# A change to a kernel

A Trainium2 kernel in raw Bass. Each change is traced through the code before it is run; then its result is given, and at the end why.

## The inputs

From the reference program:

~~~python
D_MODEL = 1024
BATCH = 1
SEQ = 1024
DEPTH = 1
GLA_HEADS = 4
GLA_KEY_DIM = D_MODEL // 2
GLA_VALUE_DIM = D_MODEL
GLA_HEAD_K = GLA_KEY_DIM // GLA_HEADS
GLA_HEAD_V = GLA_VALUE_DIM // GLA_HEADS
GATE_RANK = 16
GATE_NORMALIZER = 16.0
CHUNK = 64
POOL_GROUPS = 4
POOL_WIDTH = D_MODEL // 2
POOL_GROUP_W = POOL_WIDTH // POOL_GROUPS
POOL_OUT_GROUP_W = D_MODEL // POOL_GROUPS
POOL_WINDOWS = (2, 4, 8, 16)
N_BRANCHES = 2
D_FF = -(-8 * D_MODEL // (3 * 256)) * 256
IN_WIDTH = 2 * GLA_KEY_DIM + 2 * GLA_VALUE_DIM + 2 * GATE_RANK + POOL_WIDTH + N_BRANCHES * D_MODEL
EPS = 1e-6
ML_HEADS = 4
ML_QK = 64
ML_V = 128
ML_CONV = 4
ML_CHUNK = 64
MLA_HEADS = 8
MLA_NOPE = 64
MLA_ROPE = 32
MLA_V = 64
MLA_Q_RANK = 256
MLA_KV_RANK = 128
ROPE_THETA = 10000.0
Q_BLOCK = 128
D_FF_2 = 4 * D_MODEL
ML_WIDTH = ML_HEADS * ML_V
MLA_WIDTH = MLA_HEADS * MLA_V
MIX_WIDTH = ML_WIDTH + MLA_WIDTH
QK_COLS = 2 * ML_HEADS * ML_QK
GATE_COLS = 2 * ML_HEADS
_drawn_inputs = setup_inputs
def setup_inputs(seed=0):
    out = dict(first_inputs(seed))
    for name, value in second_inputs(seed + 1).items():
        if name != "x":
            out[name + "_2"] = value
    return out
def setup_inputs(seed=0):
    import zlib
    import numpy as np
    out = dict(_drawn_inputs(seed))
    spreads = {}
    factors = {'b_decay_fwd': 3.6,
     'b_decay_bwd': 3.493,
     'conv_b_2': 23.009,
     'q_norm_2': 6.955,
     'kv_norm_2': 4.3,
     'ml_head_norm_2': 8.0}
    for name, (base, spread) in spreads.items():
        noise = np.random.default_rng([zlib.crc32(name.encode()), seed]).standard_normal(out[name].shape)
        drawn = base * np.exp(spread * noise) if base else spread * noise
        out[name] = jnp.asarray(drawn.astype(out[name].dtype))
    for name, factor in factors.items():
        out[name] = (out[name] * factor).astype(out[name].dtype)
    return out
~~~

## The kernel

This version passes the check below. Parts that the changes do not touch are left out, as marked.

~~~python
import itertools
from contextlib import ExitStack
import concourse.bass as bass
from concourse import mybir
ALU = mybir.AluOpType
ACT = mybir.ActivationFunctionType
AX = mybir.AxisListType
F32 = mybir.dt.float32
F32R = mybir.dt.float32r
I32 = mybir.dt.int32
BF16 = mybir.dt.bfloat16
P = 128
D = 1024
T = 1024
KT = D // P
HALF = 512
EPS = 1e-6
# ... lines 18 to 21 left out
BIG = 3.0e38
# ... lines 23 to 39 left out
U_QKV = U_IN2 + N_IN2
U_WO2 = U_QKV + 16
# ... lines 42 to 92 left out
    for first, versions, at, free in ((0, (1, 2, 3), [order.index(r) for r in range(7)], 7),
                                      (P2, (4, 5, 6, 7), [5, 1, 2, 0, 4, 3, 6], 7)):
# ... lines 95 to 116 left out
class Step:
    def __init__(self, c, s=0, i=0):
        self.c, self.s, self.i = c, s, i
    def __add__(self, k):
        return Step(self.c + k, self.s, self.i)
    def times(self, m, plus=0):
        v = self.c * m + plus
        return self.i * (self.s * m) + v if self.s else v
    @property
    def par(self):
        return self.c % 2
    def nth(self, plus=0):
        v = self.c // 2 + 1 + plus
        return self.i * (self.s // 2) + v if self.s else v
    def landed(self):
        return self.i * (8 * self.s) + LANDED[self.c] if self.s else LANDED[self.c]
SEMS = ("p_norm pt_out w_hi w_split unit_done sq_done sq_added norm_sum norm_mean rstd_ready hi_ready lo_ready "
        "consts_ready vec_loaded vec_t xt_tr cols_ready xt_ev x_spilled gla_loaded "
        "qk_loaded v_loaded r_loaded wup_zero z_ready vt_ready sc_ready kdt_ready kv_ready "
        "o_ready o_sum o_stored z_log vtok_ready e_ready sc_fwd kdtok_ready osq_ready r_silu o_rstd o_hi "
        "rmask_ready z_min la_ready b_step dec_ready qk_weighted sc_tile state_step o_norm o_gate "
        "o_lo wpool_loaded u_loaded yb_ready gates_sig merged_hi pool_consts pool_step "
        "pooled_ready merged_lo yb_scaled merged_ready g_again h_times y_made fin_done "
        "mla_loaded latent_hi rope_sin kr_copied vh_tok p_ready mixa_hi ang_step "
        "latent_lo cs_moved lat_loaded side_sq lat_sum lat_mean lat_rstd lat_normed q_copied q_a q_rope rs_inv mixa_lo s_stat "
        "vh_t s_ready pt_ready pv_ready gates_loaded conv_loaded mv_loaded om_loaded "
        "f_log mq_stored  qk_back w_summed num_copied den_ready hsq_sum conv_silu mv_tok om_sig st_exp h_sq h_rstd mixm_hi ml_consts w_ready "
        "m_step g_step conv_step st_w h_step mixm_lo am_t mv_t st_ready ho_ready "
        "y_scaled x_added out_t out_ev x3_turned x3_out").split()
PAIRED = ("x_loaded o_back gab_loaded  r_stored stored unit_out w_landed x_back x1_spilled").split()
LATER = {"sw_sum": ("z_log", 24), "sw_hi": ("e_ready", 32), "sw_lo": ("state_step", 56),
         "s_product": ("kv_ready", 16), "s_first": ("kdtok_ready", 8), "s_post": ("qk_weighted", 32),
         "s_pre": ("b_step", 24), "b_hi": ("vtok_ready", 8), "b_lo": ("la_ready", 8), "t_made": ("dec_ready", 8),
# ... lines 150 to 156 stand in the diff
OPERANDS = (("r_loaded", 64), ("v_loaded", 64), ("qk_loaded", 128), ("o_stored", 96), ("u_loaded", 64),
            ("gla_loaded", 48), ("wpool_loaded", 16))
ROWS_LATER = (("conv_loaded", 16), ("mla_loaded", 32))
# ... lines 160 to 165 left out
def two_block_kernel(nc, A, out):
    ctx = ExitStack()
    def dram(name, shape):
        return nc.dram_tensor(name, shape, F32, kind="Internal").ap()
# ... lines 170 to 192 left out
    with ctx:
        def sb(name, shape, dt=F32, c=ctx):
            return c.enter_context(nc.sbuf_tensor(name, shape, dt))
        S = {n: ctx.enter_context(nc.semaphore(n)) for n in SEMS}
# ... lines 197 to 202 left out
        def count(name, *v):
            if name in ("op_landed", "x1_back"):
                return S[name][v[0]], (OPERANDS if name == "op_landed" else X1_BACK)[v[0]][1] + v[1]
            if len(v) == 2:
                return S[name][v[0]], LATER_PAIRED[name][1][v[0]] + v[1]
            return S[name], LATER[name][1] + v[0]
# ... lines 209 to 215 left out
        PS = [ctx.enter_context(nc.psum_tensor(f"ps{i}", [P, T], F32)) for i in range(4)]
        acc = sb("acc", [P, KT, T])
        raw = sb("w_raw", [P, 2, KT * P])
        whi = sb("w_hi_t", [P, 2, KT * P], F32R)
        wlo = sb("w_lo_t", [P, 2, KT * P], F32R)
# ... lines 221 to 223 left out
        ident = sb("ident", [P, P])
        ones = sb("ones", [P, P])
        maskb = sb("maskb", [P, P])
        negm = sb("negm", [P, P])
        cols = sb("cols", [P, NVEC])
        small = sb("small", [P, 64])
# ... lines 230 to 264 left out
        with ExitStack() as s:
            kT = sb("kT", [P, 8, T], F32, s)
            Vt = sb("Vt", [P, C, 8, 64], F32, s)
            x4 = sb("x4", [P, 4, T], F32, s)
# ... lines 269 to 280 left out
        def at(name, shape, kb, dt=F32):
            return nc.alloc_sbuf_tensor_at(name, shape, dt, offset=LEFT + int(kb * KB))
        LEFT = 16512
        R0 = 75.5
        ophi = [at(f"op_hi{r}", [P, 4, HALF], R0 + 16 * r, F32R) for r in range(8)]
        oplo = [at(f"op_lo{r}", [P, 4, HALF], R0 + 16 * r + 8, F32R) for r in range(8)]
        fresh = [at(f"op_raw{r}", [P, 4, HALF], R0 + 16 * r + 8) for r in range(8)]
        ophi3 = [at(f"op3_hi{r}", [P, 3, HALF], R0 + 16 * r, F32R) for r in range(8)]
        oplo3 = [at(f"op3_lo{r}", [P, 3, HALF], R0 + 16 * r + 6, F32R) for r in range(8)]
        fresh3 = [at(f"op3_raw{r}", [P, 3, HALF], R0 + 16 * r + 6) for r in range(8)]
        first_block = at("first_block", [P, 4, HALF], R0 + 112)
        s4_first, p6_first = at("sw_sum4", [P, 4 * P], R0 + 98), at("s_p6", [P, HALF], R0 + 112)
# ... lines 293 to 296 left out
        sums_at = {0: (68, R0 + 122, R0 + 120), 1: (R0 + 112, R0 + 114, R0 + 116),
                   P2: (R0 + 120, R0 + 122, R0 + 124), None: (64, 66, 68)}
        wsums_ = {q: [at(f"sw_sum{q}_{i}", [P, 4 * P], kb) for i, kb in enumerate(kbs)] for q, kbs in sums_at.items()}
        first_, u2a, u2b, u3_ = [at(f"s_{n}", [P, HALF], kb) for n, kb in
                                 (("p0", R0 + 128), ("u2", R0 + 130), ("u2_of_1", R0 + 118), ("u3", 70))]
# ... lines 302 to 304 left out
        sqa, sqb_, ssqA, ssqB = [at(n, [P, T], R0 + kb) for n, kb in
                                 (("sq_a", 32), ("sq_b", 36), ("sq_sum_a", 40), ("sq_sum_b", 28))]
        raw_in2, whi_in2, wlo_in2 = (at("w_raw_in2", [P, KT * P], R0 + 12), at("w_hi_in2", [P, KT * P], R0 + 60, F32R),
                                     at("w_lo_in2", [P, KT * P], R0 + 44, F32R))
        g1hi, g1lo = at("g1hi", [P, KT, T], R0 + 64, F32R), at("g1lo", [P, KT, T], R0 + 96, F32R)
        negg = emcol[:, 0:KT]
        sqe, ssqe = at("sq_end", [P, 2, T], R0), at("sq_sum_end", [P, T], R0 + 8)
# ... lines 312 to 317 stand in the diff
        O_ORDER = (0, 1, 2, 3, 4, 6, 7, 5)
        gq, gk, gv, gr = acc[:, 0, :], acc[:, 1, :], acc[:, 2:4, :], acc[:, 4:6, :]
        rmask, bm = acc[:, 6, :], acc[:, 7, :]
        lrT = ssq[0:32, :]
        block = ctx.enter_context(nc.Block())
        def load_unit(sp, u, src, nk=KT, parts=None):
            if u.c >= 2:
                sp.wait_ge(S["w_split"], u.times(1, -1))
            dst = raw[:, u.par, 0:nk * P].rearrange("p (k c) -> p k c", k=nk)
            for (a, b, s_) in parts or [(0, P, src)]:
                sp.dma_start(dst[:, :, a:b], s_).then_inc(S["w_landed"][u.par], 16)
        def head_unit(h, i):
            nk = 2 - i
            return Step(U_QKV + 2 * h + i), nk, slice(h % 4 * 2 * P, (h % 4 * 2 + nk) * P)
        def load_head(sp, h, i, parts):
            u, nk, s = head_unit(h, i)
            if h != 1:
                sp.wait_ge(S["w_split"], u.times(1, -3 if h else -1))
            dst = raw[:, u.par, s].rearrange("p (k c) -> p k c", k=nk)
            for (a, b, s_) in parts:
                sp.dma_start(dst[:, :, a:b], s_).then_inc(S[ODD_HEADS[i][0]] if h % 2 else S["w_landed"][u.par], 16)
        def split_head(pool, h, i):
            u, nk, s = head_unit(h, i)
            r, hi, lo = raw[:, u.par, s], whi[:, u.par, s], wlo[:, u.par, s]
# ... lines 342 to 344 left out
            else:
                pool.wait_ge(S["w_landed"][u.par], u.landed())
            if h in (0, 4):
                pool.wait_ge(S["unit_done"], u.times(1, -1))
            pool.tensor_tensor(hi, r, ones[:, 0:1].to_broadcast([P, nk * P]), ALU.mult).then_inc(S["w_hi"], 1)
            pool.wait_ge(S["w_hi"], u.times(1, 1))
            pool.tensor_tensor(lo, r, hi.bitcast(F32), ALU.subtract).then_inc(S["w_split"], 1)
# ... lines 352 to 354 left out
        def split_unit(pool, u, nk=KT, pieces=1):
            n = nk * P // pieces
            pool.wait_ge(S["w_landed"][u.par], u.landed())
            if u.c >= 2:
                pool.wait_ge(S["unit_done"], u.times(1, -1))
            cuts = [slice(i * n, (i + 1) * n) for i in range(pieces)]
            for s in cuts:
                ins = pool.tensor_tensor(whi[:, u.par, s], raw[:, u.par, s], ones[:, 0:1].to_broadcast([P, n]), ALU.mult)
            ins.then_inc(S["w_hi"], 1)
            pool.wait_ge(S["w_hi"], u.times(1, 1))
            for s in cuts:
                ins = pool.tensor_tensor(wlo[:, u.par, s], raw[:, u.par, s], whi[:, u.par, s].bitcast(F32), ALU.subtract)
            ins.then_inc(S["w_split"], 1)
        def split_hi(act, u):
            act.wait_ge(S["w_landed"][u.par], u.landed())
            act.wait_ge(S["unit_done"], u.times(1, -1))
            act.activation(whi[:, u.par, :], raw[:, u.par, :], ACT.Copy).then_inc(S["w_hi"], 1)
        def split_lo(pool, u):
            pool.wait_ge(S["w_hi"], u.times(1, 1))
            pool.tensor_tensor(wlo[:, u.par, :], raw[:, u.par, :], whi[:, u.par, :].bitcast(F32), ALU.subtract)\
                .then_inc(S["w_split"], 1)
        def mm_unit(pe, u, xhi, xlo, nk=KT, wait_k=None, pair=None, to=None, ks=None, w=None, begin=True, end=True,
                    halves=(0, 1), back=-1):
            pe.wait_ge(S["w_split"], u.times(1, 1))
# ... lines 379 to 395 left out
            if end:
                mm.then_inc(S["unit_done"], 1)
# ... lines 398 to 434 left out
        def norm_mean(dve, name, nk, ps=2):
# ... lines 436 to 440 left out
            dve.reciprocal(tok(0), tok(0)).then_inc(S["norm_mean"], 1)
# ... lines 442 to 448 left out
        def scale_hi(act, k, src, g, hi):
            act.activation(hi[:, k, :], src, ACT.Copy, scale=g).then_inc(S["hi_ready"], 1)
# ... lines 451 to 475 left out
        def store_dve(dve, u, first, before, pair=None):
            dve.wait_ge(S["unit_done"], u.times(1, 1))
# ... lines 478 to 493 left out
        def start_pool(pool):
            pool.memset(ident[:, :], 0.0).then_inc(S["consts_ready"], 1)
            pool.memset(ones[:, :], 1.0).then_inc(S["consts_ready"], 1)
            pool.memset(maskb[:, :], 1.0).then_inc(S["consts_ready"], 1)
            pool.memset(negm[:, :], 0.0).then_inc(S["consts_ready"], 1)
            pool.wait_ge(S["consts_ready"], 4)
            pool.affine_select(out=ident[:, :], in_=ident[:, :], compare_op=ALU.not_equal, fill=1.0, base=0,
                               pattern=[[-1, P]], channel_multiplier=1).then_inc(S["consts_ready"], 1)
            pool.affine_select(out=maskb[:, :], in_=maskb[:, :], compare_op=ALU.is_gt, fill=0.0, base=0,
                               pattern=[[-1, P]], channel_multiplier=1).then_inc(S["consts_ready"], 1)
            pool.affine_select(out=negm[:, :], in_=negm[:, :], compare_op=ALU.is_ge, fill=-BIG, base=0,
                               pattern=[[-1, P]], channel_multiplier=1).then_inc(S["consts_ready"], 1)
# ... lines 506 to 518 left out
        def start_pe(pe):
            pe.wait_ge(S["consts_ready"], N_CONST)
            for h in range(2):
                if h == 1:
                    pe.wait_ge(S["vec_loaded"], 16 * len(VEC_ROWS))
                    pe.transpose(PS[2][:, 0:NVEC], vrow[0:NVEC, :], ident[0:NVEC, 0:NVEC]).then_inc(S["vec_t"], 1)
                pe.wait_ge(S["x_loaded"][h], 16)
                for k in range(KT):
# ... lines 527 to 530 left out
                    for c in range(4):
                        tr = pe.transpose(bank[:, c * P:(c + 1) * P],
                                          xin[:, 4 * h + c, k * P:(k + 1) * P], ident[:, :])
                    tr.then_inc(S["xt_tr"], 1)
# ... lines 535 to 647 left out
        def gla_pe(pe):
# ... lines 649 to 659 left out
            def turn_v(h):
# ... lines 661 to 663 left out
                for half in range(2):
# ... lines 665 to 669 left out
                    for c in range(4):
                        for e in range(2):
                            tr = pe.transpose(PS[2 + half][:, c * 256 + e * P:c * 256 + (e + 1) * P],
                                              gv[:, e, (4 * half + c) * P:(4 * half + c + 1) * P], ident[:, :])
                    tr.then_inc(S["vt_ready"], 1)
# ... lines 675 to 686 left out
            def turn_k(h, d):
# ... lines 688 to 692 left out
                for c in range(C):
                    tr = pe.transpose(PS[2][:, c * P:(c + 1) * P], kd[:, c * P:(c + 1) * P], ident[:, :])
                tr.then_inc(S["kdt_ready"], 1)
# ... lines 696 to 718 left out
            def square_sum(h):
# ... lines 720 to 723 left out
                sum_tokens(pe, 3, [mn]).then_inc(S["o_sum"], 1)
            def spread_norm(h):
                pe.wait_ge(S["o_norm"], 4 * h + 4)
                spread_tokens(pe, 3, mn).then_inc(S["o_sum"], 1)
# ... lines 728 to 768 left out
        def gla_act(act):
# ... lines 770 to 774 left out
            def gate_log(h, d):
                n = 2 * h + d
                bias = col("b_decay_bwd" if d else "b_decay_fwd", h)
# ... lines 778 to 835 left out
        def gla_dve(dve):
# ... lines 837 to 868 left out
            for h in range(GH):
                for d in range(2):
# ... lines 871 to 920 left out
                    for i in range(C - 1):
# ... lines 922 to 926 left out
                        if i == 0:
                            ins = dve.tensor_copy(St[:, d, od[1], :], kv)
                        else:
                            dve.wait_ge(S["state_step"], (C - 1) * n + i)
                            ins = dve.scalar_tensor_tensor(
# ... lines 932 to 1039 left out
        def merge_dve(dve):
# ... lines 1041 to 1047 left out
            def pool(g):
# ... lines 1049 to 1066 left out
                for n, (t, count) in enumerate(edges):
                    ins = dve.scalar_tensor_tensor(out=pooled[:, t:t + 1], in0=pooled[:, t:t + 1],
# ... lines 1069 to 1169 left out
        def add_dve(dve, u, j, ps):
            dve.wait_ge(S["unit_done"], u.times(1, 1))
# ... lines 1172 to 1230 left out
        def t34_lo(dve, i, k):
            r, what = ((2, "T3"), (5, "T4"))[i]
            dve.wait_ge(*count("t_hi", 8 + 4 * i + k + 1))
            dve.wait_ge(*count("t_made", made(what, k)))
            dve.tensor_tensor(lo_of(0, r)[:, k, :], fresh_of(0, r)[:, k, :], hi_of(0, r)[:, k, :].bitcast(F32),
                              ALU.subtract).then_inc(S["t_lo"], 1)
        def t34_hi(act, i, k):
            r, what = ((2, "T3"), (5, "T4"))[i]
            act.wait_ge(*count("t_made", made(what, k)))
# ... lines 1240 to 1361 left out
        def gate_post(dve, p, what):
# ... lines 1363 to 1369 left out
            dve.wait_ge(*count("s_post", posted(p, what)))
# ... lines 1371 to 1375 left out
        def up_post(dve, p, what):
# ... lines 1377 to 1384 left out
            dve.wait_ge(*count("s_post", posted(p, what)))
# ... lines 1386 to 1393 left out
        def mean1_dve(dve):
# ... lines 1395 to 1398 left out
            dve.reciprocal(tok(0), tok(0)).then_inc(S["norm_mean"], 1)
# ... lines 1400 to 1480 left out
        def fin_hi(act, n):
# ... lines 1482 to 1484 left out
            act.activation(g1hi[:, k, :], acc[:, k, :], ACT.Copy, scale=gg[:, k:k + 1]).then_inc(S["hi_ready"], 1)
# ... lines 1486 to 1514 left out
        def in2_weights_pool(pool, i):
            u = Step(U_IN2 + i)
            if i == 0:
                pool.wait_ge(S["w_landed"][u.par], u.landed())
                pool.tensor_tensor(whi_in2[:, :], raw_in2[:, :], ones[:, 0:1].to_broadcast([P, KT * P]), ALU.mult)\
                    .then_inc(S["w_hi"], 1)
                pool.wait_ge(S["w_hi"], u.c + 1)
                pool.tensor_tensor(wlo_in2[:, :], raw_in2[:, :], whi_in2[:, :].bitcast(F32), ALU.subtract)\
                    .then_inc(S["w_split"], 1)
# ... lines 1524 to 1538 left out
        def fin_means(dve):
# ... lines 1540 to 1546 left out
            dve.reciprocal(tok(1), tok(1)).then_inc(S["fin_done"], 1)
# ... lines 1548 to 1563 left out
        def in2_sp(sp):
            for j, t in enumerate(IN2_ORDER):
                if j == 0:
                    sp.wait_ge(*count("s_product", done(LAST[3], 6)))
                    sp.dma_start(raw_in2[:, :].rearrange("p (k c) -> p k c", k=KT),
                                 w_in2[:, :, IN2_COLS[t]:IN2_COLS[t] + P]).then_inc(S["w_landed"][par(U_IN2)], 16)
# ... lines 1570 to 1593 left out
        def in2_pool(pool):
            for j in range(N_IN2):
                if j >= 2:
                    split_unit(pool, Step(U_IN2 + j))
# ... lines 1598 to 1603 stand in the diff
                if j == 0:
                    mm_unit(pe, Step(U_IN2), g1hi, g1lo, ks=FIN, w=(whi_in2, wlo_in2), wait_k=lambda k:
                            pe.wait_ge(S["lo_ready"], OPERAND["mix2"] + FIN.index(k) + 1))
# ... lines 1607 to 1611 left out
                if j == 8:
                    pe.wait_ge(S["g_step"], 3 * C - 1)
                    pe.wait_ge(S["rstd_ready"], NORM_AT["mix2"] + 1)
                    for w, row in enumerate((arow, mrow)):
                        for i in range(C):
                            tr = pe.transpose(PS[2][:, 32 * w + 4 * i:32 * w + 4 * i + 4],
                                              row[:, i * P:(i + 1) * P], ident[0:4, 0:4])
                    tr.then_inc(S["am_t"], 1)
# ... lines 1620 to 1698 left out
        RP = slice(64, 128)
# ... lines 1700 to 1727 left out
        def lat_means(dve):
            for i, n in enumerate((2, 1)):
# ... lines 1730 to 1733 left out
                dve.reciprocal(tok(i), tok(i)).then_inc(S["lat_mean"], 1)
# ... lines 1735 to 1745 left out
        def gates_sp(sp):
            sp.wait_ge(S["x_spilled"], 32)
            sp.wait_ge(S["stored"][U_IN2 % 2], stored2(0))
            sp.dma_start(CSQ.bitcast(I32), A["positions_2"].to_broadcast([64, T])).then_inc(S["mla_loaded"], 16)
# ... lines 1750 to 1761 left out
        def gates_act(act):
            act.wait_ge(S["gates_loaded"], 64)
            bf = small[0:4, 61:62]
            act.activation(lf, fz, ACT.Abs, bias=bf).then_inc(S["f_log"], 1)
            act.wait_ge(S["f_log"], 1)
            act.activation(lf, lf, ACT.Exp, scale=-1.0).then_inc(S["f_log"], 1)
            act.wait_ge(S["f_log"], 2)
            act.activation(lf, lf, ACT.Ln, bias=1.0).then_inc(S["f_log"], 1)
# ... lines 1770 to 1782 left out
        def rows_dve(dve, J):
            dve.wait_ge(S["m_step"], 5)
            s = slice(J * P, T)
            b = slice(J * P, (J + 1) * P)
# ... lines 1787 to 1796 left out
        def conv_dve(dve, t):
            dve.wait_ge(S["ml_consts"], 1)
# ... lines 1799 to 1807 left out
                                         scalar=col("conv_w_2", 4 * k + t), in1=cq[:, t, :],
                                         op0=ALU.mult, op1=ALU.add).then_inc(S["conv_step"], 1)
        ROT, VTH = x4[:, 0, :], x4[:, 3, :]
# ... lines 1811 to 1817 stand in the diff
            for h in range(8):
                q0 = h * 96
                load_head(sp, h, 0, [
# ... lines 1821 to 1823 left out
                if h == 2:
                    sp.wait_ge(S["unit_done"], U_QKV)
                    sp.wait_ge(S["ang_step"], 14)
                    sp.dma_start(kT[RO, :, :], KROPE.rearrange("p (o t) -> p o t", o=1).to_broadcast([32, 8, T]))\
                      .then_inc(S["kr_copied"], 16)
        def mla_pool(pool):
# ... lines 1830 to 1836 stand in the diff
            act.wait_ge(S["vh_t"], h + 1)
            act.activation(Vt[:, :, h, :], turned_values(h).rearrange("p (c e) -> p c e", c=C), ACT.Copy)\
               .then_inc(S["vh_tok"], 1)
        def mla_act(act):
            act.wait_ge(S["unit_done"], U_QKV)
            act.wait_ge(S["cs_moved"], 1)
            for h in range(8):
                uq, uk = Step(U_QKV + 2 * h), Step(U_QKV + 2 * h + 1)
                if h == 3:
                    act.wait_ge(S["mq_stored"], 64)
# ... lines 1847 to 1853 stand in the diff
                    act.wait_ge(S["vh_t"], h)
                act.activation(VTH[RP, :], PS[uk.par][RP, :], ACT.Copy).then_inc(S["unit_out"][uk.par], 1)
                if h:
                    vt_act(act, h - 1)
# ... lines 1858 to 1869 stand in the diff
                if n % 16 == 3 and n > 16:
                    mixa(act, 2 * (n // 16) - 1)
                if 50 <= n < 58 and n % 4 in (2, 3):
# ... lines 1873 to 1881 stand in the diff
            act.wait_ge(S["pt_ready"], n + 1)
# ... lines 1883 to 1888 stand in the diff
        def mixa(act, q):
            k, t, bank = half_of(q)
            act.wait_ge(S["pv_ready"], 8 * (q + 1))
# ... lines 1892 to 1897 left out
        def mla_dve(dve):
            dve.wait_ge(S["unit_done"], U_QKV)
# ... lines 1900 to 1902 left out
            for h in range(8):
                uq = Step(U_QKV + 2 * h)
                q = q_bank(h)
                dve.wait_ge(S["unit_done"], uq.times(1, 1))
                if h:
                    dve.wait_ge(S["q_rope"], h)
                if h == 7:
                    dve.wait_ge(S["kr_copied"], 16)
                dve.tensor_tensor(qT[RO, h, :], q[RO, :], ROT[RO, :], ALU.mult).then_inc(S["q_a"], 1)
                dve.wait_ge(S["q_copied"], h + 1)
                dve.tensor_tensor(x4[RO, 1, :], q[SW, :], ROT[SW, :], ALU.mult).then_inc(S["unit_out"][uq.par], 1)
# ... lines 1914 to 1937 stand in the diff
                    mixa_low(dve, 2 * (n // 16) - 1)
                if 54 <= n < 58:
# ... lines 1940 to 1946 stand in the diff
                pe.wait_ge(S["unit_out"][uk.par], uk.nth())
                if h > 1:
# ... lines 1949 to 1951 left out
                for c in range(C):
                    tr = pe.transpose(turned_values(h)[:, c * 64:(c + 1) * 64], VTH[RP, c * P:(c + 1) * P],
                                      ident[RP, RP])
                tr.then_inc(S["vh_t"], 1)
# ... lines 1956 to 1964 left out
            def scores(n):
                h, i = NQ[n]
                N = (i + 1) * P
# ... lines 1968 to 1974 stand in the diff
                                   kT[0:96, h, b:b + w], start=True, stop=True)
                mm.then_inc(S["s_ready"], 1)
            def turn(n):
                pe.wait_ge(S["p_norm"], n + 1)
# ... lines 1979 to 1985 stand in the diff
                if m == 0:
                    pe.wait_ge(S["vh_tok"], 8)
                if a and i in (0, 4):
                    pe.wait_ge(S["mixa_lo"], 2 * a - (1, 0)[i // 4])
                pe.wait_ge(S["pt_out"], 2 * m + 2)
                for j in range(i + 1):
                    for s in range(2):
                        mm = pe.matmul(PS[3][64 * s:64 * s + 64, i * P:(i + 1) * P], Vt[:, j, 2 * a + s, :],
                                       turned_p[(2 * m + s) % 4][:, j * P:(j + 1) * P], start=(j == 0), stop=(j == i))
                        if j == i:
                            mm.then_inc(S["pv_ready"], 1)
# ... lines 1997 to 2037 left out
        def head_hi(act, h, i):
            if i == 0:
                act.wait_ge(S["qk_back"], 64 * max(h + 1, 2))
            if h == 2:
                act.wait_ge(*count("qk_low", 4))
            act.activation((q_parts, k_high)[i][h], (head_q, head_k)[i][h], ACT.Copy)\
               .then_inc(count("qk_high", 0)[0], 1)
        def head_lo(dve, h, i):
# ... lines 2046 to 2051 left out
            ins = dve.scalar_tensor_tensor(out=lo, in0=x, scalar=1.0, in1=hi.bitcast(F32),
                                           op0=ALU.mult, op1=ALU.subtract)
            ins.then_inc(count("qk_low", 0)[0], 1)
        def mlstm_sp(sp):
# ... lines 2056 to 2061 left out
            for n in range(NS):
# ... lines 2063 to 2073 left out
                if n == 5:
                    sp.wait_ge(S["pv_ready"], 64)
# ... lines 2076 to 2110 left out
        def mask_dve(dve, n):
            J = n % C
# ... lines 2113 to 2117 left out
        def log_weight_act(act, n):
            h, J = n // C, n % C
            act.wait_ge(S["w_ready"], n + 1)
            act.activation(erow[n % ER][:, J * P:T], erow[n % ER][:, J * P:T], ACT.Exp,
                           bias=acol[:, 4 * J + h:4 * J + h + 1]).then_inc(S["st_exp"], 1)
# ... lines 2123 to 2150 left out
        def mlstm_pool(pool):
            def add(n):
                h, J = n // C, n % C
                pool.wait_ge(S["st_w"], n + 1)
                if n == 0:
                    pool.wait_ge(S["pv_ready"], 64)
# ... lines 2157 to 2167 left out
        def outputs(dve, h, first, last):
            den, em = column_sums(0), emcol[:, h:32:4].rearrange("p (c o) -> p c o", o=1)
            for step in range(first, last + 1):
                if step > 1:
                    dve.wait_ge(S["h_step"], HS * h + step - 1)
                if step == 1:
                    dve.wait_ge(S["den_ready"], 2 * h + 2)
                    ins = dve.scalar_tensor_tensor(out=tok(0), in0=den, scalar=-1.0, in1=em,
                                                   op0=ALU.mult, op1=ALU.max)
                if step == 2:
                    ins = dve.tensor_tensor(tok(0), den, tok(0), ALU.max)
                if step == 3:
                    ins = dve.reciprocal(tok(0), tok(0))
                if step == 4:
                    ins = dve.scalar_tensor_tensor(out=tok(1), in0=tok(0), scalar=1.0, in1=tok(0),
                                                   op0=ALU.mult, op1=ALU.mult)
                if step == 5:
                    dve.wait_ge(S["hsq_sum"], 3 * h + 2)
                    ins = dve.scalar_tensor_tensor(out=tok(2), in0=column_sums(1), scalar=1.0 / P, in1=tok(1),
                                                   op0=ALU.mult, op1=ALU.mult)
                if step == 6:
                    ins = dve.tensor_scalar(tok(2), tok(2), EPS, None, ALU.add)
                if step == 7:
                    ins = dve.reciprocal(tok(2), tok(2))
                if step == 8:
                    dve.wait_ge(S["h_rstd"], h + 1)
                    ins = dve.scalar_tensor_tensor(out=tok(0), in0=tok(0), scalar=1.0, in1=tok(2),
                                                   op0=ALU.mult, op1=ALU.mult)
                if step == 9:
                    ins = diagonal(dve, sqb, 0)
                if step == 10:
                    dve.wait_ge(S["num_copied"], 2 * h + 2)
                    dve.wait_ge(S["hsq_sum"], 3 * h + 3)
                    ins = dve.tensor_tensor(hn[h % 2], PS[3][:, :], hn[h % 2], ALU.mult)
                if step == 11:
                    dve.wait_ge(S["om_sig"], h + 1)
                    ins = dve.scalar_tensor_tensor(out=hn[h % 2], in0=hn[h % 2], scalar=col("ml_head_norm_2", h),
                                                   in1=omT[h % 2], op0=ALU.mult, op1=ALU.mult)
                ins.then_inc(S["h_step"], 1)
# ... lines 2207 to 2210 left out
        def mlstm_dve(dve):
            for n in range(NS):
                h, J = n // C, n % C
                s = slice(J * P, T)
                dve.wait_ge(S["st_exp"], n + 1)
                dve.wait_ge(S["st_ready"], n + 1)
                if n == 2:
                    dve.wait_ge(S["pv_ready"], 64)
# ... lines 2219 to 2238 left out
                    low_dve(dve, h - 1)
            outputs(dve, 3, 1, HS)
            low_dve(dve, 3)
# ... lines 2242 to 2248 stand in the diff
                pe.wait_ge(S["h_step"], HS * (h - 2) + 10)
            for c in range(C):
                tr = pe.transpose(turned_at(h)[:, c * P:(c + 1) * P], vTm[:, c * P:(c + 1) * P], ident[:, :])
            tr.then_inc(S["mv_t"], 1)
# ... lines 2253 to 2259 stand in the diff
                pe.wait_ge(S["mv_tok"], 1)
            if n >= 2:
                pe.wait_ge(S["st_w"], n - 1)
            b = slice(J * P, (J + 1) * P)
# ... lines 2264 to 2271 left out
        def sum_columns(pe, i, src, half):
            for c in range(4 * half, 4 * half + 4):
                mm = pe.matmul(column_sums(i)[:, c, :], src[:, c * P:(c + 1) * P], ones[:, 0:1], start=True, stop=True)
# ... lines 2275 to 2313 left out
        HT = (slice(0, HALF), slice(HALF, T))
# ... lines 2315 to 2335 left out
        def wo2_pe(pe):
            def late(k):
# ... lines 2338 to 2361 left out
            mm_unit(pe, first, m2hi, m2lo, ks=(4, 5, 6, 7, 0, 1, 2), wait_k=late, end=False)
# ... lines 2363 to 2365 left out
            for n in range(2, len(TILES2)):
                j, t = TILES2[n]
                mm_unit(pe, Step(U_WO2 + n), m2hi, m2lo, halves=(t,), wait_k=between[n] if n in between else None)
# ... lines 2369 to 2384 left out
        def half_spread(pe, t):
            pe.wait_ge(S["norm_mean"], 3 * (NORM_AT[PM[t]] + 1))
            pe.matmul(PS[2][:, HT[t]], ones[:, :], ssq[:, HT[t]], start=True, stop=True).then_inc(S["norm_sum"], 1)
# ... lines 2388 to 2396 left out
        def x3_turn(pe, t, n):
# ... lines 2398 to 2401 left out
            for c in range(4):
                a = t * HALF + c * P
                tr = pe.transpose(PS[3][:, m % 2 * HALF + c * P:m % 2 * HALF + (c + 1) * P],
                                  acc[:, XO[t][n], a:a + P], ident[:, :])
            tr.then_inc(S["x3_turned"], 1)
        def wo2_act(act):
            def tile(n):
                j, t = TILES2[n]
                u = Step(U_WO2 + n)
                act.wait_ge(S["unit_done"], u.times(1, 1))
# ... lines 2412 to 2488 left out
        def wo2_dve(dve):
# ... lines 2490 to 2495 left out
            def mean(t):
# ... lines 2497 to 2503 left out
                dve.reciprocal(tok(0)[:, c, :], tok(0)[:, c, :]).then_inc(S["norm_mean"], 1)
                dve.wait_ge(S["norm_mean"], 3 * n - 1)
                dve.tensor_tensor(by_tile(ssq[:, :])[:, c, :],
                                  ident[:, :].rearrange("p (o t) -> p o t", o=1).to_broadcast([P, 4, P]),
                                  tok(0)[:, c, :].to_broadcast([P, 4, P]), ALU.mult).then_inc(S["norm_mean"], 1)
# ... lines 2509 to 2534 left out
            def sum34(i, k):
                dve.wait_ge(*count2("t_made", 8))
                if i == 0:
                    ins = dve.tensor_tensor(t_of(2, k), first_block[:, k, :], t_of(1, k), ALU.subtract)
                else:
                    ins = dve.scalar_tensor_tensor(out=t_of(5, k), in0=acc[:, 4 + k, HT[0]], scalar=col(G3, 4 + k),
                                                   in1=t_of(1, k), op0=ALU.mult, op1=ALU.subtract)
                ins.then_inc(S["t_made"], 1)
# ... lines 2543 to 2627 left out
        def weight_sums(pool, p, which):
# ... lines 2629 to 2638 left out
            elif which == 2:
# ... lines 2640 to 2642 left out
                if p == 0:
                    pool.wait_ge(S["unit_done"], U_WO + KT)
# ... lines 2645 to 2653 left out
        def weight_hi(act, m):
# ... lines 2655 to 2663 left out
            if m in (0, 2):
                act.wait_ge(S["unit_done"], U_WO + KT - (1, None, 0)[m])
# ... lines 2666 to 2669 left out
            if M2 <= m < M2 + 2:
                act.wait_ge(S["unit_done"], U_END - 1 + m - M2)
# ... lines 2672 to 2889 left out
        def f2_sp(sp):
            x3_sp(sp, 0, 2)
            sp.wait_ge(S["w_split"], U_END)
            pair_weights(sp, P2)
            x3_sp(sp, 2, 6)
            sp.wait_ge(S["unit_done"], U_END)
# ... lines 2896 to 3031 left out
        def output_dve(dve, p):
# ... lines 3033 to 3038 left out
            def pre(tile, half, src, what):
                dve.wait_ge(*count("s_post", posted(p, what)))
# ... lines 3041 to 3131 left out
        def end_adds(dve, p):
            for i in range(2):
# ... lines 3134 to 3136 left out
                if m == POST:
                    ins = dve.tensor_copy(ssqe[:, :], sqe[:, m % 2, :])
                else:
                    ins = dve.tensor_tensor(ssqe[:, :], ssqe[:, :], sqe[:, m % 2, :], ALU.add)
                ins.then_inc(S["sq_added"], 1)
        def end_turn(pe, n):
# ... lines 3143 to 3148 left out
            for c in range(C):
                tr = pe.transpose(PS[n % 2][:, c * P:(c + 1) * P], src[:, c * P:(c + 1) * P], ident[:, :])
            tr.then_inc(S["out_t"], 1)
# ... lines 3152 to 3185 left out
        def end_turn_block(pe, i):
# ... lines 3187 to 3190 left out
            for c in range(4):
                tr = pe.transpose(PS[b][:, (4 * h + c) * P:(4 * h + c + 1) * P],
                                  block_gained(i)[:, c * P:(c + 1) * P], ident[:, :])
            tr.then_inc(S["out_t"], 1)
# ... lines 3195 to 3213 left out
        def end_scale(dve, h):
# ... lines 3215 to 3220 left out
            dve.reciprocal(s, s).then_inc(S["norm_mean"], 1)
# ... lines 3222 to 3256 left out
        def _(sp):
# ... lines 3258 to 3267 left out
            for j in range(2):
                load_unit(sp, Step(U_WO2 + j), w_out2[:, :, j * P:(j + 1) * P])
# ... lines 3270 to 3274 left out
        def _(pool):
# ... lines 3276 to 3278 left out
            mid_pool(pool)
            for j in range(2 * KT):
                split_unit(pool, Step(U_YA + j))
# ... lines 3282 to 3289 stand in the diff
            x3_pool(pool)
            f2_pool(pool)
        @block.scalar
# ... lines 3293 to 3361 left out
    shape, dtype = OUTS[0]
# ... lines 3363 to 3366 left out
~~~

## The check

Each version is built for the chip and then run in the instruction-level simulator with its race detector on. The run must end, and the outputs must be finite and agree with the reference within bounds. A version can fail by a data race, a semaphore race, a deadlock, NaN or inf, wrong values, a read of memory that it has not written, or a refusal by the build. The simulator fills memory that was never written with NaN and refuses most reads of bytes that still belong to an earlier tile. The race detector takes semaphore waits and drains, with what follows from them, as order. Queue order serves between TensorE's matmuls and transposes, except in the row-tile case below; on another engine it does not order a compute instruction's write after an earlier compute instruction's read, whatever the distance. It also counts as data races, when nothing orders them, two engines on one PSUM bank and 32-partition quadrant, reads included; two matmuls from different row tiles of one tiling mode into one bank and quadrant; and two Pool instructions in which different Q7 cores both read or both write the same 16 partitions, the cores being counted from each operand's start partition. A wait on an engine's compute instruction covers its earlier compute instructions. Most reads of SBUF or PSUM bytes last written under another tensor's name are refused, padding included.

## Change 1, to the kernel above

~~~diff
--- before.py
+++ after.py
@@ -150,7 +150,7 @@
          "t_hi": ("osq_ready", 8), "t_lo": ("z_min", 8), "h_floor": ("o_norm", 16), "h_square": ("gates_sig", 16),
          "h_mixed": ("o_gate", 16), "op_hi": ("o_hi", 8), "op_lo": ("o_lo", 8), "y_gained": ("sc_ready", 8),
          "out_row": ("kdt_ready", 8), "x3_squared": ("g_step", 24), "x3_summed": ("conv_step", 16), "qk_high": ("yb_ready", 8),
-         "qk_low": ("yb_scaled", 8), "s_masked": ("o_sum", 8),
+         "qk_low": ("yb_scaled", 8),
          "x3_last_spilled": ("mv_loaded", 64)}
 LATER_PAIRED = {"sw_landed": ("gab_loaded", (128, 128)), "hid_stored": ("o_back", (80, 16)),
                 "x3_back": ("x_loaded", (16, 16)), "x3_spilled": ("x1_spilled", (64, 64))}
@@ -312,6 +312,7 @@
         ytok = at("y_turned", [P, KT, C, P], R0 + 48)
         x3t = at("x_by_token", [P, C, T], R0 + 96)
         orow = at("out_rows", [P, 4, T], R0 + 80)
+        mask_row = at("mask_row", [P, T], R0 + 128)
         ylast = at("y_last", [P, 2, HALF], R0 + 16)
         o_tile = [kd[:, :], kdtok[:, :, :].rearrange("p c t -> p (c t)")]
         oback = [acc[:, a, :] for a in (0, 1, 2, 3, 6, 7)] + o_tile
@@ -1598,6 +1599,11 @@
                 if j == 2:
                     pool.wait_ge(S["unit_done"], U_IN2 + 2)
                     pool.memset(cb[:, :, 0:3], 0.0).then_inc(S["ml_consts"], 1)
+                    pool.memset(mask_row[:, :], 0.0).then_inc(S["ml_consts"], 1)
+                    pool.wait_ge(S["ml_consts"], 2)
+                    last = mask_row[:, T - P:T]
+                    pool.affine_select(out=last, in_=last, compare_op=ALU.is_ge, fill=-BIG, base=0,
+                                       pattern=[[-1, P]], channel_multiplier=1).then_inc(S["ml_consts"], 1)
         def in2_pe(pe):
             pe.wait_ge(*count("s_post", posted(P1_LAST - 1, "12")))
             for j in range(N_IN2):
@@ -1811,7 +1817,7 @@
         QK_SCALE = 96.0 ** -0.5
         qT = acc
         NQ = [(2 * a + s, i) for a in range(4) for i in range(C) for s in range(2)]
-        turned_p = [x4[:, 2, :], x4[:, 3, :]] + [at(f"p_turned{n}", [P, T], kb)[:, :] for n, kb in ((2, 107.5), (3, 111.5))]
+        turned_p = [at(f"p_turned{n}", [P, T], kb)[:, :] for n, kb in enumerate((75.03125, 107.5, 79.03125, 111.5))]
         def q_bank(h):
             return PS[h % 2 * 2]
         def mla_sp(sp):
@@ -1830,7 +1836,27 @@
             for h in range(8):
                 for i in range(2):
                     split_head(pool, h, i)
-            pool.wait_ge(S["pv_ready"], 16)
+            for n, (h, i) in enumerate(NQ):
+                N = (i + 1) * P
+                pool.wait_ge(S["rs_inv"], n + 1)
+                pool.tensor_scalar(x4[:, n % 4, 0:N], x4[:, n % 4, 0:N], sm(n, 2), None, ALU.mult)\
+                    .then_inc(S["p_norm"], 1)
+                if 16 <= n < 48 and n % 2:
+                    wo2_piece(pool, (n - 16) // 2)
+        def wo2_piece(pool, p):
+            u, i = Step(U_WO2 + p // 8), p % 8
+            s = slice(i % 4 * 2 * P, i % 4 * 2 * P + 2 * P)
+            if i == 0:
+                pool.wait_ge(S["w_landed"][u.par], u.landed())
+                pool.wait_ge(S["unit_done"], u.times(1, -1))
+            if i == 4:
+                pool.wait_ge(S["w_hi"], u.times(1, 1))
+            if i < 4:
+                ins = pool.tensor_tensor(whi[:, u.par, s], raw[:, u.par, s], ones[:, 0:1].to_broadcast([P, 2 * P]), ALU.mult)
+            else:
+                ins = pool.tensor_tensor(wlo[:, u.par, s], raw[:, u.par, s], whi[:, u.par, s].bitcast(F32), ALU.subtract)
+            if i % 4 == 3:
+                ins.then_inc(S[("w_hi", "w_split")[i // 4]], 1)
         def turned_values(h):
             return PS[3][:, h % 2 * HALF:h % 2 * HALF + HALF]
         def vt_act(act, h):
@@ -1847,7 +1873,7 @@
                 act.wait_ge(S["unit_done"], uq.times(1, 1))
                 act.activation(qT[NOPE, h, :], q_bank(h)[NOPE, :], ACT.Copy).then_inc(S["q_copied"], 1)
                 if h == 7:
-                    act.activation(small[:, 44:45], ones[:, 0:1], ACT.Exp)
+                    act.activation(small[:, 52:53], ones[:, 0:1], ACT.Exp)
                 act.wait_ge(S["unit_done"], uk.times(1, 1))
                 act.activation(kT[NOPE, h, :], PS[uk.par][NOPE, :], ACT.Copy)
                 if h:
@@ -1858,12 +1884,10 @@
             vt_act(act, 7)
             for n, (h, i) in enumerate(NQ):
                 N = (i + 1) * P
-                act.wait_ge(S["s_stat"], 2 * n + 2)
-                if n >= 2:
-                    act.wait_ge(S["pt_ready"], n - 1)
-                act.activation(x4[:, n % 2, 0:N], PS[n % 2][:, 0:N], ACT.Exp, bias=sm(n, 1), scale=QK_SCALE,
-                               accum_out=sm(n, 2)).then_inc(S["p_ready"], 1)
-                if n:
+                act.wait_ge(S["s_stat"], n + 1)
+                act.activation(x4[:, n % 4, 0:N], x4[:, n % 4, 0:N], ACT.Exp, bias=sm(n, 0), scale=-1.0,
+                               accum_out=sm(n, 1)).then_inc(S["p_ready"], 1)
+                if n and n % 2 == 0:
                     pt_copy(act, n - 1)
                 if n % 16 == 11:
                     mixa(act, 2 * (n // 16))
@@ -1873,9 +1897,8 @@
                     head_hi(act, (n - 50) // 4, n % 2)
                 if n >= 58 and n < 62:
                     log_weight_act(act, n - 58)
-            pt_copy(act, 63)
         def sm(n, what):
-            c = 40 + 5 * (n % 2) + what
+            c = 40 + 3 * (n % 4) + what
             return small[:, c:c + 1]
         def pt_copy(act, n):
             N = (NQ[n][1] + 1) * P
@@ -1883,6 +1906,12 @@
             if n >= 4:
                 act.wait_ge(S["pv_ready"], n - 3)
             act.activation(turned_p[n % 4][:, 0:N], PS[2][:, 0:N], ACT.Copy).then_inc(S["pt_out"], 1)
+        def pt_copy_dve(dve, n):
+            N = (NQ[n][1] + 1) * P
+            dve.wait_ge(S["pt_ready"], n + 1)
+            if n >= 4:
+                dve.wait_ge(S["pv_ready"], n - 3)
+            dve.tensor_copy(turned_p[n % 4][:, 0:N], PS[2][:, 0:N]).then_inc(S["pt_out"], 1)
         def half_of(q):
             t = slice(q % 2 * HALF, q % 2 * HALF + HALF)
             return 4 + q // 2, t, PS[3][:, t]
@@ -1914,24 +1943,21 @@
                 dve.wait_ge(S["unit_out"][uq.par], uq.nth())
                 dve.wait_ge(S["q_a"], h + 1)
                 dve.tensor_tensor(qT[RO, h, :], qT[RO, h, :], x4[RO, 1, :], ALU.add).then_inc(S["q_rope"], 1)
-            def normalise(n):
-                N = (NQ[n][1] + 1) * P
-                dve.wait_ge(S["p_ready"], n + 1)
-                dve.reciprocal(sm(n, 3), sm(n, 2)).then_inc(S["rs_inv"], 1)
-                dve.wait_ge(S["rs_inv"], n + 1)
-                dve.tensor_scalar(x4[:, n % 2, 0:N], x4[:, n % 2, 0:N], sm(n, 3), None, ALU.mult)\
-                   .then_inc(S["p_norm"], 1)
+            dve.wait_ge(S["ml_consts"], 3)
             for n, (h, i) in enumerate(NQ):
                 N = (i + 1) * P
                 dve.wait_ge(S["s_ready"], n + 1)
-                late = PS[n % 2][:, N - P:N]
-                dve.tensor_tensor(late, late, negm[:, :], ALU.add).then_inc(S["s_masked"], 1)
-                dve.wait_ge(*count("s_masked", n + 1))
-                dve.tensor_reduce(sm(n, 0), PS[n % 2][:, 0:N], AX.X, ALU.max).then_inc(S["s_stat"], 1)
-                dve.wait_ge(S["s_stat"], 2 * n + 1)
-                dve.tensor_scalar(sm(n, 1), sm(n, 0), -QK_SCALE, None, ALU.mult).then_inc(S["s_stat"], 1)
+                if n == 3:
+                    dve.wait_ge(S["vh_t"], 8)
+                if n >= 4:
+                    dve.wait_ge(S["pt_ready"], n - 3)
+                dve.tensor_tensor_reduce(x4[:, n % 4, 0:N], PS[n % 2][:, 0:N], mask_row[:, T - N:T], -QK_SCALE, BIG,
+                                         ALU.add, ALU.min, sm(n, 0)).then_inc(S["s_stat"], 1)
                 if n:
-                    normalise(n - 1)
+                    dve.wait_ge(S["p_ready"], n)
+                    dve.reciprocal(sm(n - 1, 2), sm(n - 1, 1)).then_inc(S["rs_inv"], 1)
+                if n >= 2 and n % 2 == 0:
+                    pt_copy_dve(dve, n - 2)
                 if n % 16 == 12:
                     mixa_low(dve, 2 * (n // 16))
                 if n % 16 == 4 and n > 16:
@@ -1940,7 +1966,10 @@
                     mask_dve(dve, n - 54)
                 if 52 <= n < 60 and n % 4 in (0, 1):
                     head_lo(dve, (n - 52) // 4, n % 2)
-            normalise(63)
+            dve.wait_ge(S["p_ready"], 64)
+            dve.reciprocal(sm(63, 2), sm(63, 1)).then_inc(S["rs_inv"], 1)
+            pt_copy_dve(dve, 62)
+            pt_copy_dve(dve, 63)
         def mla_pe(pe):
             def turn_values(h):
                 uk = Step(U_QKV + 2 * h + 1)
@@ -1968,7 +1997,7 @@
                 if i == 0:
                     pe.wait_ge(S["q_rope"], h + 1)
                 if n >= 2:
-                    pe.wait_ge(S["p_ready"], n - 1)
+                    pe.wait_ge(S["s_stat"], n - 1)
                 for b in range(0, N, HALF):
                     w = min(HALF, N - b)
                     mm = pe.matmul(PS[n % 2][:, b:b + w], qT[0:96, h, i * P:(i + 1) * P],
@@ -1979,7 +2008,7 @@
                 if n:
                     pe.wait_ge(S["pt_out"], n)
                 for j in range(NQ[n][1] + 1):
-                    tr = pe.transpose(PS[2][:, j * P:(j + 1) * P], x4[:, n % 2, j * P:(j + 1) * P], ident[:, :])
+                    tr = pe.transpose(PS[2][:, j * P:(j + 1) * P], x4[:, n % 4, j * P:(j + 1) * P], ident[:, :])
                 tr.then_inc(S["pt_ready"], 1)
             def values(m):
                 a, i = m // C, m % C
@@ -2242,7 +2271,7 @@
         def turn_v(pe, h):
             pe.wait_ge(S["mv_loaded"], 16 * (h + 1))
             if h == 0:
-                pe.wait_ge(S["p_ready"], 64)
+                pe.wait_ge(S["s_stat"], 64)
             if h == 1:
                 pe.wait_ge(S["mixa_lo"], 8)
             if h >= 2:
@@ -2253,7 +2282,7 @@
         def weight_scores(pe, n):
             h, J = n // C, n % C
             if n == 0:
-                pe.wait_ge(S["p_ready"], 63)
+                pe.wait_ge(S["s_stat"], 63)
             if J == 0:
                 pe.wait_ge(*count("qk_low", 2 * h + 2))
             if n == 1:
@@ -3282,8 +3311,6 @@
             f1_pool(pool)
             in2_pool(pool)
             mla_pool(pool)
-            for j in range(2):
-                split_unit(pool, Step(U_WO2 + j), pieces=4)
             mlstm_pool(pool)
             for n in range(2, len(TILES2)):
                 split_lo(pool, Step(U_WO2 + n))
~~~

### Trace

1. Hunks in order.
- `LATER` loses `s_masked`.
- `mask_row` [P, T] is placed at R0+128.
- `in2_pool` fills it; `ml_consts` now reaches 3.
- `turned_p` moves off `x4[:, 2]` and `x4[:, 3]` to kb 75.03125, 107.5, 79.03125, 111.5.
- `mla_pool` scales the exponentials (`p_norm`), drops `pv_ready` 16, and splits two WO2 units through `wo2_piece`.
- The dummy Exp goes to `small` column 52.
- ACT's exp works in place in `x4[:, n % 4]`, with odd copies only; `sm` becomes 40+3*(n%4)+what.
- `pt_copy_dve` is new. DVE does one `tensor_tensor_reduce` per tile, a reciprocal, and the even copies plus 62 and 63.
- PE waits `s_stat` before reusing score banks and reads `x4[:, n % 4]`.
- `turn_v` and `weight_scores` wait on `s_stat`. The two pieced splits go from the pool block.

2. `s_masked`: its increment and only printed wait leave together. It was an alias of `o_sum` past 8, and the other printed uses of `o_sum` are GLA ones. Closed.

3. Space for `mask_row`: LEFT 16512 + 203.5*1024 = 224896, plus 4096 = 228992. The limit is 224*1024 = 229376, so 384 bytes remain. Legal.

4. Does `mask_row` tread on live data? `first_` and `u2a` share R0+128 to R0+132. The memset follows `pool.wait_ge(S["unit_done"], U_IN2 + 2)`. Unit U_IN2 reads all of g1 through `lo_ready`. Printed lines place no later F1 use there. Scoped tensors of lines 269 to 280 are left out, so that overlap cannot be judged.

5. Mask contents. The memset and the `affine_select` are separated by `pool.wait_ge(S["ml_consts"], 2)`. The select keeps p - c >= 0 and fills -3e38 otherwise, the causal pattern. At i=0, T-N:T is exactly the masked block; at i=7 it is the whole row, zeros first. DVE waits `ml_consts` 3, covering both writes. `conv_dve` waits 1, whose first increment still comes from the `cb` memset on the same engine, issued first. Closed.

6. Arithmetic. The output is (s+mask)*(-QK_SCALE), and the minimum starting from BIG is -QK_SCALE*max. ACT forms exp(-x + min) = exp(QK_SCALE*(s-max)). The masked entry is about 3e37, finite, so exp gives 0. Only one tensor input is PSUM and the mask is SBUF, which suits the Trainium skill's PSUM page on VectorE operands. The sum lands in `sm(n, 1)`, the reciprocal in `sm(n, 2)`, and Pool multiplies by it. Values agree with the old form.

7. Statistics columns: n%4=3 ends at 51, and 52 is the dummy. `bf` is 61. Reuse at n=4 of column 40: ACT exp 0 read it, and DVE had waited `p_ready` 3 at n=3. Column 42 is rewritten at n=5 by reciprocal 4; DVE waited `pt_ready` 2, which follows `p_norm` 2, covering Pool's scale 0. ACT's rewrite of 41 at n=4 follows `s_stat` 5, after reciprocal 0. Closed for printed users.

8. `x4` ring, middle trip n=20, slot 0. `dve.wait_ge(S["pt_ready"], n - 3)` gives 17, so turn(16) has read the slot. ACT waits `s_stat` 21; DVE waits `p_ready` 21 before reciprocal 20; Pool waits `rs_inv` 21; PE waits `p_norm` 21. Ordered.

9. First trips of `x4`. Slot 0 held ROT, whose DVE readers at h=7 are covered by DVE's waits on `q_a` 8 and `unit_out`. Slot 3 held VTH; `vh_t` 8 covers PE's readers. Slot 1 is harder: the h=7 add reads `x4[RO, 1, :]` and increments `q_rope` to 8. At n=1 DVE writes slot 1, and its own queue does not order that. What orders them? Only `s_ready` 2 stands before it. scores(1) visibly waits `q_rope` 2. The old writer was ACT after `s_stat`, which covered the add.

10. Can a PE wait close it? scores(0) reads `kT[0:96, 0]`, whose rope rows come by the DMA counted in `kr_copied`. DVE waits `kr_copied` only at h=7, so PE likely learns of it by a wait of its own or from a DVE h=7 instruction, and `q_rope` 1 is not enough. Such a wait would stand in lines 1956 to 1964 or past 1997, both left out. If it is `q_rope` 8, slot 1 is ordered; if only `unit_out` or `kr_copied`, it is not. This stays open. Slot 2 has no printed holder in this phase beyond the old turned buffer.

11. Copies. ACT does 1, 3, ..., 61 at even n; DVE does 0, 2, ..., 60 at n=2, ..., 62, then 62 and 63. That is 64 in all. turn(n) waits `pt_out` n and copy n waits `pt_ready` n+1, so increments from two engines alternate strictly and never meet one wait in two ways. PS[2] is never touched by two engines at once.

12. Ring of `turned_p`: copy 20 waits `pv_ready` 17, and pair m=8's s=0 stream ends with count 17. Copy 21 waits 18. Correct.

13. Deadlock? turn(1) needs copy 0, done by DVE at n=2 after `s_ready` 3. turn(1) already needed reciprocal 1, made at n=2 before as well as now, so PE must already issue scores(2) first. ACT copy 1 at n=2 waits turn(1), which needs reciprocal 1 and copy 0, both DVE at n=2 after `p_ready` 2. ACT's exp 1 came earlier. Last: reciprocal 63, copy 62, turn(63), copy 63. No cycle.

14. Score banks: the only reader of PS[n%2] is DVE's reduce, so `s_stat` n-1 frees it for scores(n). For the mLSTM, `s_stat` 63 covers PS[0] and 64 covers PS[1].

15. WO2 pieces: n odd 17 to 47 gives p 0 to 15. i=0 waits the landing and `unit_done`; i=3 increments `w_hi`; i=4 waits it; i=7 increments `w_split`. Four slices of 256 cover 1024. Counts match the removed splits. The dropped `pv_ready` 16 is replaced by `rs_inv` 18 before piece 0. Pool operands are all SBUF, full 128 partitions.

16. `turned_p` at 75.03125 to 83.03125: no printed name is live there during attention, though the scoped layout is left out. Copies write before `values` reads, under the same names.

17. Weighing: formulas, counts, rings and end trips close. The riskiest new access is DVE's write of `x4[:, 1]` at n=1 against the h=7 add. Only a PE wait behind `s_ready` 2 can close it, and the `kr_copied` placement points to one. Second is the unseen placement of the moved buffers. The forecast leans to a pass, with a data race as the main alternative.

Verdict before the run: it passes the check (chance of passing: 60 in 100).

### Result

The version failed with a data race.

~~~text
RaceCondition: Single-core race (core 0)
WRITE(x4) without proper synchronization with prior op READ(x4) which is DVE instruction #1039, but this WRITE is only synchronized with DVE instructions through #1038.
Prior Instruction I-21575 : DVE TensorTensor wait:S[q_a]>=8 out=[dt.float32@acc_set+531456:[[8192, 32], [1, 1024]]] in=[dt.float32@acc_set+531456:[[8192, 32], [1, 1024]], dt.float32@x4_set+263168:[[4096, 32], [1, 1024]]] op=AluOpType.add  update:S[q_rope]++1
Current Instruction I-21580 : DVE TENSOR_TENSOR_REDUCE_ADD_MIN wait:S[s_ready]>=2 out=[dt.float32@x4_set+1024:[[4096, 128], [1, 128]], dt.float32@small_set+43:[[64, 128], [1, 1]]] in=[dt.float32@ps1_set:[[1024, 128], [1, 128]], dt.float32@mask_row_147_set+896:[[1024, 128], [1, 128]], 300000000000000000000000000000000000000, -0.10206207261596575] isa_opcode=174 verify=True op_name=TENSOR_TENSOR_REDUCE_ADD_MIN rd1_en=True subdim=0 shape=CustomDveShape.TTSS imm2=0.0 row=1 perf_max=0 stateful=False 
~~~

## Trying a fix

Steps 9 and 10 left this open: I-21575 is the h=7 add reading `x4[RO, 1, :]`, and I-21580, the n=1 reduce with only `s_ready` 2, overwrites slot 1. DVE must wait for its own `q_rope` 8 before the tile loop.

~~~diff
--- before.py
+++ after.py
@@ -1945,4 +1945,5 @@
                 dve.tensor_tensor(qT[RO, h, :], qT[RO, h, :], x4[RO, 1, :], ALU.add).then_inc(S["q_rope"], 1)
             dve.wait_ge(S["ml_consts"], 3)
+            dve.wait_ge(S["q_rope"], 8)
             for n, (h, i) in enumerate(NQ):
                 N = (i + 1) * P
~~~

The eight adds are already issued and each raises `q_rope` by one, so the wait always ends and orders the add's read before the slot 1 write. No count or space changes. Slots 0 and 3 already have waits, and later rounds use `pt_ready`. The remaining risk is a second fault after n=1, likely in the moved `turned_p` or `mask_row` against left-out buffers. A pass is favoured. Chance of passing: 77 in 100.

The patched version passed the check.

The pass bears out that an order from the last add to the slot 1 write was missing; the DVE wait on the add's increment supplies it. It cures the fault: nothing of the change is taken back, and only the n=0 reduce, which writes slot 0 and needs no order after that add, waits for it as well. The forecast's second fault in the moved buffers did not appear, though `mask_row`, `turned_p` and the WO2 pieces were not tested alone. The patched version was not run on a chip.

## Why change 1 failed

The deciding rule comes from the check: on an engine other than TensorE, queue order does not order a compute instruction's write after an earlier compute instruction's read. In the kernel before the change, ACT's Exp was the first attention writer of slot 1. It waited for `s_stat` 4, a later DVE increment, which covered the add.

A chip would likely not be harmed (not run). The add's SBUF operands start at partition 64, while the next Vector compute instruction, the n=0 reduce, reads and writes SBUF from partition 0. Under the Trainium skill's VectorE model such an instruction is held until all earlier ones finish, and the n=1 write follows it in a strict FIFO. If so, the patch states for the check an order that a chip would keep already.

The trace in hindsight. Step 9 found the exact pair and asked the right question. Step 10 left it open, and step 17 leaned towards a pass: "Only a PE wait behind `s_ready` 2 can close it, and the `kr_copied` placement points to one."

That was assumed, and the pointer was also wrong in substance. In the h=7 trip DVE waits on `kr_copied` before its multiplies and before the add, so a PE wait on the same DMA says nothing about the add. Step 10 itself had granted this.

The printed code pointed the other way. `scores` waits `q_rope` at `h + 1` for each head, which would be redundant if PE had already waited for 8. DVE's own printed waits between the h=7 add and the n=1 write are `ml_consts` 3 and `s_ready` 1 and 2, none of them raised by the add.

The counts in steps 7, 11, 12 and 15 recount correctly. Step 11's "alternate strictly" fails only at the end, where copies 62 and 63 are both DVE's; the waits that it names still order them. Step 17's second worry, the placement of the moved buffers, brought no failure in the patched version.

To carry over. When a write into a reused buffer moves from another engine to the engine whose own earlier compute instruction reads that buffer, find a semaphore wait or a drain that orders the write after that last read; a wait that reaches a later compute instruction of the reading engine covers the read too. The old writer's cross-engine wait no longer supplies it, and the checker does not accept queue order for a compute instruction's write after an earlier compute instruction's read on any engine but TensorE.
